# A change to a kernel

A Trainium2 kernel in Tile for eight cores. Each change is traced through the code before it is run; then its result is given, and at the end why.

## The inputs

From the reference program:

~~~python
D_MODEL = 1024
BATCH = 1
SEQ = 128
DEPTH = 1
DEC_BATCH = 1
DEC_SEQ = 512
PAST_LEN = 128
GRID_W = 64
N_HEADS = 8
QK_NOPE = 64
QK_ROPE = 32
V_HEAD = 64
Q_LORA = 256
KV_LORA = 128
ROPE_AXIS = QK_ROPE // 2
ROPE_BASE = 10000.0
ATTN_SCALE = (QK_NOPE + QK_ROPE) ** -0.5
Q_BLOCK = 128
D_CONV = D_MODEL
CONV_W = 3
N_GROUPS = 4
EXP_PER_GROUP = 8
N_EXPERTS = N_GROUPS * EXP_PER_GROUP
TOP_K = 2
D_EXPERT = 256
EPS = 1e-6
IN_COLS = 3 * D_CONV + Q_LORA + KV_LORA + QK_ROPE + 2 * D_MODEL
kernel_name = "hybrid_dit_conv_mla_hmoe_step"
_drawn_inputs = setup_float32
def setup_float32(seed: int = 0) -> dict:
    key = jax.random.key(0)
    ks = jax.random.split(key, 32)
    f32 = jnp.float32
    def nrm(k, shape, scale):
        return jax.random.normal(k, shape, f32) * scale
    def gain(k, shape):
        return 1.0 + 0.05 * jax.random.normal(k, shape, f32)
    L = DEPTH
    return {
        'x_prompt': nrm(ks[0], (BATCH, SEQ, D_MODEL), 1.0),
        'x_sample': nrm(ks[1], (DEC_BATCH, DEC_SEQ, D_MODEL), 1.0),
        'cache_ckv': nrm(ks[2], (DEC_BATCH, DEPTH, PAST_LEN, KV_LORA), 1.0),
        'cache_krope': nrm(ks[3], (DEC_BATCH, DEPTH, PAST_LEN, QK_ROPE), 1.0),
        'c': nrm(ks[4], (DEC_BATCH, D_MODEL), 1.0),
        'c_ctx': nrm(ks[5], (D_MODEL,), 1.0),
        'norm1': gain(ks[6], (L, D_MODEL)),
        'w_ada': nrm(ks[7], (L, D_MODEL, 6 * D_MODEL), D_MODEL ** -0.5),
        'b_ada': nrm(ks[8], (L, 6 * D_MODEL), 0.02),
        'w_in': nrm(ks[9], (L, D_MODEL, IN_COLS), D_MODEL ** -0.5),
        'conv_w': nrm(ks[10], (L, CONV_W, D_CONV), CONV_W ** -0.5),
        'w_conv_out': nrm(ks[11], (L, D_CONV, D_MODEL), D_CONV ** -0.5),
        'q_norm': gain(ks[12], (L, Q_LORA)),
        'w_uq': nrm(ks[13], (L, Q_LORA, N_HEADS * (QK_NOPE + QK_ROPE)), Q_LORA ** -0.5),
        'kv_norm': gain(ks[14], (L, KV_LORA)),
        'w_ukv': nrm(ks[15], (L, KV_LORA, N_HEADS * (QK_NOPE + V_HEAD)), KV_LORA ** -0.5),
        'w_o': nrm(ks[16], (L, N_HEADS * V_HEAD, D_MODEL), (N_HEADS * V_HEAD) ** -0.5),
        'w_mix_out': nrm(ks[17], (L, D_MODEL, D_MODEL), D_MODEL ** -0.5),
        'norm2': gain(ks[18], (L, D_MODEL)),
        'w_grp': nrm(ks[19], (L, D_MODEL, N_GROUPS), D_MODEL ** -0.5),
        'w_exp': nrm(ks[20], (L, D_MODEL, N_EXPERTS), D_MODEL ** -0.5),
        'w_up': nrm(ks[21], (L, N_EXPERTS, D_MODEL, D_EXPERT), D_MODEL ** -0.5),
        'w_gate': nrm(ks[22], (L, N_EXPERTS, D_MODEL, D_EXPERT), D_MODEL ** -0.5),
        'w_down': nrm(ks[23], (L, N_EXPERTS, D_EXPERT, D_MODEL), D_EXPERT ** -0.5),
        'final_norm': gain(ks[24], (D_MODEL,)),
    }
def setup_float32(seed=0):
    import zlib
    import numpy as np
    out = dict(_drawn_inputs(seed))
    spreads = {}
    factors = {'cache_ckv': 3.464, 'cache_krope': 5.759, 'q_norm': 8.0}
    for name, (base, spread) in spreads.items():
        noise = np.random.default_rng([zlib.crc32(name.encode()), seed]).standard_normal(out[name].shape)
        drawn = base * np.exp(spread * noise) if base else spread * noise
        out[name] = __import__('jax').numpy.asarray(drawn.astype(out[name].dtype))
    for name, factor in factors.items():
        out[name] = (out[name] * factor).astype(out[name].dtype)
    return out
def setup_inputs():
    return {k: jnp.asarray(v).astype(jnp.bfloat16) for k, v in setup_float32(0).items()}
~~~

## The kernel

This version passes the check below. Parts that the changes do not touch are left out, as marked.

~~~python
import numpy as np
from concourse import mybir
import concourse.bass as bass
from concourse.kernels.custom_comms.mesh import tile_mesh_einops_device
from concourse.masks import make_identity
BF = mybir.dt.bfloat16
F32 = mybir.dt.float32
ACT = mybir.ActivationFunctionType
ALU = mybir.AluOpType
AX = mybir.AxisListType
G8 = [list(range(8))]
MESH = ("core_a", "core_b", "hbm")
EPS = 1e-6
SCALE = 96.0 ** -0.5
def input_shard_spec():
    return {
        "w_conv_out": (None, None, MESH),
        "w_o": (None, None, MESH),
        "w_uq": (None, None, MESH),
        "w_ukv": (None, None, MESH),
    }
def _tables():
# ... lines 23 to 46 left out
def kernel(tc, ins, outs):
    nc = tc.nc
    I32, U32, F16 = mybir.dt.int32, mybir.dt.uint32, mybir.dt.float16
    t_own, t_q, t_moe = _tables()
    d_own = nc.inline_tensor(t_own, name="rope_own")
    d_q = nc.inline_tensor(t_q, name="rope_q")
    d_moe = nc.inline_tensor(t_moe, name="moe_const")
    hd = nc.dram_tensor("h2_rows", [80, 8, 1024], BF)
    yd = nc.dram_tensor("y_rows", [640, 1024], BF)
    V, A, P = nc.vector, nc.scalar, nc.gpsimd
    class T:
        @staticmethod
        def matmul(*a, **kw):
            return tc.keep_in_program_order(nc.tensor.matmul(*a, **kw))
        @staticmethod
        def transpose(*a, **kw):
            return tc.keep_in_program_order(nc.tensor.transpose(*a, **kw))
    def mesh(out, in_, **kw):
        tile_mesh_einops_device(tc, out, in_, replica_groups=G8, **kw)
    with tc.sbuf_pool(name="sb", bufs=1) as sb, tc.psum_pool(name="ps", bufs=1) as pp:
        def S(shape, dt=BF, name=None, **kw):
            return sb.tile(shape, dt, name=name, **kw)
        def PB(name, dt=F32):
            return pp.tile([128, 1024], dt, name=name, tag="b2", bufs=3)
        def PS(name, dt=F32):
            return pp.tile([128, 512], dt, name=name, tag="b1", bufs=2)
        hist = []
        pin = tc.keep_in_program_order
        def behind(ins, prev):
            tc.add_manual_dep(ins.ins, prev.ins.name, mybir.DependencyInfo(mybir.DependencyClass.NoSync, mybir.DependencyReason.DATA), reason="issue order")
            return ins
        gate = [None]
        def load(dst, src, depth=3):
            d = nc.sync.dma_start(dst, src)
            if gate[0] is not None:
                tc.add_manual_dep(d.ins, gate[0].ins.name, mybir.DependencyInfo(mybir.DependencyClass.Sync, mybir.DependencyReason.DATA), reason="behind an exchange")
                gate[0] = None
            if len(hist) >= depth:
                tc.add_manual_dep(d.ins, hist[-depth].ins.name, mybir.DependencyInfo(mybir.DependencyClass.Sync, mybir.DependencyReason.DATA), reason="pace")
            hist.append(d)
            return d
        cr = S([16, 128], name="cr")
# ... lines 89 to 102 left out
        A.activation(tdum[:], mh[:], ACT.Tanh)
        def warm(n, big=False):
            pw = PB("pw") if big else PS("pw")
            for i in range(n):
                T.matmul(pw[:, 0:128], lhsT=ones[:], rhs=ones[:], start=True, stop=True)
        wa1 = S([128, 8, 256], name="wa1", tag="X9")
# ... lines 109 to 125 left out
        mc = S([128, 160], F32, name="mc")
        nc.sync.dma_start(mc[:], d_moe[:, :])
        wl = S([128, 8, 448], name="wl", tag="X6")
        for i in range(2):
            load(wl[:, 4 * i:4 * i + 4, 0:416], win[:, 4 * i:4 * i + 4, 3072:3488], 4)
        wcv = S([128, 3, 8, 128], name="wcv", tag="X7")
        for i in (1, 2, 0):
            for hf in range(2):
                load(wcv[:, i, 4 * hf:4 * hf + 4], win[:, 4 * hf:4 * hf + 4, bass.ds(pid * 128 + i * 1024, 128)])
        def rsqrt(y, ms):
            return P.tensor_tensor(y, ms, mh[0:y.shape[0], 0:y.shape[1]], ALU.pow)
        warm(28)
        pc = PS("pc", BF)
        T.transpose(pc[:, 0:16], cr[:], idb[0:16, 0:16])
        th = S([128, 16], F32, name="th")
        A.activation(th[:], pc[:, 0:16], ACT.Tanh, scale=0.5)
        sc32 = S([128, 16], F32, name="sc32")
        V.scalar_tensor_tensor(sc32[:], th[:], 1.0, pc[:, 0:16], ALU.add, ALU.mult)
        scT = S([128, 8, 4], name="scT")
        scv = sc32[:].rearrange("p (c k) -> p c k", c=2)
        schi = scT[:, :, 0:2].rearrange("p k c -> p c k")
        V.tensor_scalar(schi, scv, 0.5, None, ALU.mult)
        V.scalar_tensor_tensor(scT[:, :, 2:4].rearrange("p k c -> p c k"), scv, 0.5, schi, ALU.mult, ALU.subtract)
        def modpart(w, nm, tag, **kw):
            ps = PS(tag)
            for m in range(nm):
                for k in range(8):
                    T.matmul(ps[:, 4 * m:4 * m + 4], lhsT=w[:, k, m * 128:(m + 1) * 128], rhs=scT[:, k, :], start=(k == 0), stop=(k == 7))
            snd = S([128, nm * 4], F32, name=tag + "s")
            V.tensor_copy(snd[:], ps[:, 0:nm * 4])
            rcv = S([128, 8, nm * 4], F32, name=tag + "r")
            mesh(rcv[:], snd[:], repeat="R p f -> S p R f", **kw)
            return rcv
        def modsum(rcv, n, bias, name, prev=None):
            t = S([128, n, 2], F32, name=name)
            r4 = rcv[:].rearrange("p r (j c) -> p (r j) c", c=4)
            ins = V.tensor_tensor(t[:], r4[:, :, 0:2], r4[:, :, 2:4], ALU.add)
            if prev is not None:
                behind(ins, prev)
            V.tensor_tensor(t[:], t[:], bias.unsqueeze(2).broadcast_to([128, n, 2]), ALU.add)
            return t
        junk = S([128, 512], F32, name="junk")
        so = S([80, 2], F32, name="so")
        A.activation(junk[0:80, :], xo[:, 0:512], ACT.Square, scale=1.0 / 32, accum_out=so[:, 0:1])
        junk2 = S([80, 512], name="junk2", tag="tz")
        V.scalar_tensor_tensor(junk2[:], xo[:, 512:1024], 1.0 / 1024, xo[:, 512:1024], ALU.mult, ALU.mult, accum_out=so[:, 1:2])
        ro = S([80, 2], F32, name="ro")
        V.scalar_tensor_tensor(so[:, 0:1], so[:, 0:1], EPS, so[:, 1:2], ALU.add, ALU.add)
        rsqrt(ro[:, 0:1], so[:, 0:1])
        xon = S([80, 1024], F32, name="xon", tag="txon")
        A.activation(xon[:, 0:512], xo[:, 0:512], ACT.Copy, scale=ro[:, 0:1])
        V.tensor_scalar(xon[:, 512:1024], xo[:, 512:1024], ro[:, 0:1], None, ALU.mult)
        m1 = modpart(wa1, 2, "m1")
        pv = PS("pv", BF)
        T.transpose(pv[:, 0:128], vr[:], idb[:])
        vT = S([128, 128], F32, name="vT")
        V.tensor_copy(vT[:], pv[:, 0:128])
        pxo = PB("pxo")
        for k in range(8):
# ... lines 185 to 189 left out
        V.scalar_tensor_tensor(a1[:], mod1[:, 8:16, :], 1.0, vT[:, 48:56].unsqueeze(2).broadcast_to([128, 8, 2]), ALU.add, ALU.mult)
        def pyv(ps):
            return ps[:].rearrange("p (b f) -> p b f", b=2)[:, :, 0:320].rearrange("p b (k t) -> p b k t", k=4)
        hoT = S([128, 8, 80], name="hoT")
# ... lines 194 to 225 left out
        for i, src in enumerate((hoT, hoL)):
            for k in range(8):
                T.matmul(pl[0:80, 0:448], lhsT=src[:, k, :], rhs=wl[:, k, :], start=(i + k == 0), stop=(i + k == 8))
        sl = S([80, 2], F32, name="sl")
        A.activation(junk[0:80, 0:256], pl[0:80, 0:256], ACT.Square, scale=1.0 / 16, accum_out=sl[:, 0:1])
        A.activation(junk[0:80, 256:384], pl[0:80, 256:384], ACT.Square, scale=128.0 ** -0.5, accum_out=sl[:, 1:2])
        rl = S([80, 2], F32, name="rl")
        V.tensor_scalar(sl[:], sl[:], EPS, None, ALU.add)
        rl_i = rsqrt(rl[:], sl[:])
        lat = S([80, 512], F32, name="lat", tag="tlat")
        P.memset(lat[:, 384:448], 0.0)
        V.tensor_scalar(lat[:, 0:256], pl[0:80, 0:256], rl[:, 0:1], None, ALU.mult)
        V.tensor_scalar(lat[:, 256:384], pl[0:80, 256:384], rl[:, 1:2], None, ALU.mult)
        kt1 = S([80, 32], F32, name="kt1")
        kt2 = S([80, 32], F32, name="kt2")
# ... lines 241 to 251 left out
        gate[0] = V.tensor_tensor(latT[:], plt[:, 0:320].rearrange("p (b t) -> p b t", b=4), lgain[:].unsqueeze(2).broadcast_to([128, 4, 80]), ALU.mult)
# ... lines 253 to 273 left out
        def load_expert(g):
            for i, nm in enumerate(("w_gate", "w_up")):
                src = ins[nm][0, bass.ds(pid + g * 8, 1)].rearrange("o (k p) f -> (o p) k f", p=128)
                for hf in range(2):
                    load(wgu[:, g, i, 4 * hf:4 * hf + 4], src[:, 4 * hf:4 * hf + 4])
            src = ins["w_down"][0, bass.ds(pid + g * 8, 1)].rearrange("o (k p) d -> (o p) k d", p=128)
            for f in range(2):
                load(wdn[:, g, f], src[:, f])
# ... lines 282 to 286 left out
        warm(12)
        def proj(w, name, ps=None, ks=range(8)):
            ps = PB(name) if ps is None else ps
            for k in ks:
                T.matmul(ps[:, 0:512], lhsT=w[:, k, :], rhs=hT[:, :, k, 16:80], start=(k == 0), stop=(k == 7))
                T.matmul(ps[:, 512:640], lhsT=w[:, k, :], rhs=hT[:, :, k, 0:16], start=(k == 0), stop=(k == 7))
            return ps
        LO, HI = range(4), range(4, 8)
# ... lines 295 to 298 left out
        U = S([128, 644], F32, name="U", tag="f1")
# ... lines 300 to 302 left out
        V.tensor_tensor(U[:, 515:643], pu[:, 512:640], cg[:, 512:640], ALU.mult)
        qsw = wuq[:, :, 96:128].rearrange("p k (a h j) -> p k a h j", a=2, h=2)
        qrw = wuq[:, :, 64:96].rearrange("p k (a h j) -> p k a h j", a=2, h=2)
        for a in range(2):
            behind(P.tensor_scalar(qsw[:, :, a, 0, :], qrw[:, :, a, 1, :], -1.0, None, ALU.mult), rl_i)
            behind(P.tensor_copy(qsw[:, :, a, 1, :], qrw[:, :, a, 0, :]), rl_i)
        pct = PS("pct", BF)
        for b in range(2):
            T.transpose(pct[:, b * 128:(b + 1) * 128], cch[:, b * 128:(b + 1) * 128], idb[:])
# ... lines 312 to 336 left out
        oT = S([64, 640], name="oT")
        st = {}
        def s0(j):
            nk, k0 = (640, 0) if j < 4 else (128, 640)
            qs = slice(j * 128, (j + 1) * 128)
            pS = PB("pS")
            T.matmul(pS[:, 0:min(nk, 512)], lhsT=qa[:, qs], rhs=ka[:, k0:k0 + min(nk, 512)], start=True, stop=True)
            if nk > 512:
                T.matmul(pS[:, 512:640], lhsT=qa[:, qs], rhs=ka[:, 512:640], start=True, stop=True)
            mx = S([128, 4], F32, name="mx%d" % j)
            st["r", j] = V.tensor_reduce(mx[:, 0:1], pS[:, 0:nk], AX.X, ALU.max)
            V.tensor_scalar(mx[:, 1:2], mx[:, 0:1], -SCALE, None, ALU.mult)
            pn = S([128, 640], name="pn", tag="pn", bufs=2)
            A.activation(pn[:, 0:nk], pS[:, 0:nk], ACT.Exp, scale=SCALE, bias=mx[:, 1:2], accum_out=mx[:, 2:3])
            V.reciprocal(mx[:, 3:4], mx[:, 2:3])
            st[j] = (nk, k0, mx, pn)
        def s1(j):
            nk, k0, mx, pn = st[j]
            pt = pp.tile([128, 1024], BF, name="pt", tag="b1", bufs=2)
            for b in range(nk // 128):
                T.transpose(pt[:, b * 128:(b + 1) * 128], pn[:, b * 128:(b + 1) * 128], idb[:])
            pT = S([128, 640], name="pT", tag="pT", bufs=2)
            if j % 2:
                A.activation(pT[:, 0:nk], pt[:, 0:nk], ACT.Copy)
            else:
                V.tensor_copy(pT[:, 0:nk], pt[:, 0:nk])
            st[j] = (nk, k0, mx, pT)
        def s2(j):
            nk, k0, mx, pT = st[j]
            po = PS("po")
            for b in range(nk // 128):
                T.matmul(po[:, 0:64], lhsT=pT[:, b * 128:(b + 1) * 128], rhs=va[:, k0 // 128 + b, :], start=(b == 0), stop=(b == nk // 128 - 1))
            on = S([128, 64], name="on", tag="on", bufs=2)
            V.tensor_scalar(on[:], po[:, 0:64], mx[:, 3:4], None, ALU.mult)
            st[j] = on
        def s3(j):
            pot = PS("pot", BF)
            T.transpose(pot[0:64, 0:128], st[j][:], idb[:])
            st["o"] = V.tensor_copy(oT[:, j * 128:(j + 1) * 128], pot[0:64, 0:128])
        def z_out(pbg):
            z = S([128, 640], name="z", tag="tz")
            V.tensor_tensor(z[:, 0:512], pbg[:, 0:512], cv[:, 1:513], ALU.mult)
            V.tensor_tensor(z[:, 512:640], pbg[:, 512:640], cv[:, 515:643], ALU.mult)
            za = S([128, 8, 640], name="za", tag="X1")
            mesh(za[:], z[:], repeat="R p f -> S p R f")
            return za
        tg = S([128, 2, 640], F32, name="tg", tag="X7")
        def gate_out(i, ps):
            A.activation(tg[:, i, :], ps[:, 0:640], ACT.Tanh, scale=0.5)
        cv = S([128, 644], F32, name="cv", tag="f2")
        cs = S([128, 2, 642], F32, name="cs", tag="X6")
        A.activation(cv[:, 1:643], U[:, 1:643], ACT.Copy, scale=vT[:, 76:77])
        for i in range(2):
            A.activation(cs[:, i], U[:, 2 * i:642 + 2 * i], ACT.Copy, scale=vT[:, 75 + 2 * i:76 + 2 * i])
            P.tensor_tensor(cv[:, 1:643], cv[:, 1:643], cs[:, i], ALU.add)
        pf = {}
        def fill(w, name, q):
            if q == 0:
                pf[name] = PB(name)
            proj(w, name, pf[name], range(2 * q, 2 * q + 2))
        def fb(q):
            fill(wcv[:, 0], "pbg", q)
        def fg(i, q):
            fill(wg[:, i], "pg%d" % i, q)
            if q == 3:
                gate_out(i, pf["pg%d" % i])
        s0(0)
        s0(1)
        fb(0)
        fb(1)
        s1(0)
        s0(2)
# ... lines 409 to 427 left out
        s3(2)
        m2 = modpart(wa2, 4, "m2", stream="side")
        s2(4)
        s3(3)
        fg(1, 0)
        s3(4)
        oa = S([64, 8, 640], name="oa", tag="X3")
        mesh(oa[:], oT[:], repeat="R p f -> S p R f")
        mod2 = modsum(m2, 32, vT[:, 16:48], "mod2", st["o"])
        a2 = S([128, 8, 2], F32, name="a2")
        V.scalar_tensor_tensor(a2[:], mod2[:, 16:24, :], 1.0, vT[:, 56:64].unsqueeze(2).broadcast_to([128, 8, 2]), ALU.add, ALU.mult)
        def expand(src, mul, name):
            t = S([128, 8, 80], F32, name=name)
            for c, lo, hi in ((1, 0, 16), (0, 16, 80)):
                A.activation(t[:, :, lo:hi], src[:, :, c:c + 1].broadcast_to([128, 8, hi - lo]), ACT.Copy, scale=mul)
            return t
        g1e = expand(mod2[:, 0:8, :], 0.5, "g1e")
        s2e = expand(mod2[:, 8:16, :], 1.0, "s2e")
        a2e = expand(a2[:], 1.0, "a2e")
# ... lines 447 to 454 left out
        V.scalar_tensor_tensor(yc[:], tg[:, 0, :], 1.0, pyc[:, 0:640], ALU.add, ALU.mult)
        def natural(src, dst, nm):
            pn_ = PB(nm)
            for k in range(8):
                T.transpose(pn_[0:80, k * 128:(k + 1) * 128], src[:, k, :], idf[:])
            A.activation(dst, pn_[0:80, :], ACT.Copy)
# ... lines 461 to 479 left out
        s2n = S([80, 1024], F32, name="s2n", tag="X8")
# ... lines 481 to 486 left out
        V.tensor_copy(swr[:], psw[0:80, 0:36])
        natural(s2e, s2n[:], "pg2")
        ckp = S([128, 2, 128], name="ckp")
        for b in range(2):
            P.tensor_copy(ckp[:, b, :].rearrange("p (r t) -> p r t", r=8), la[:, :, 2 + b, 0:16])
        pck = PS("pck", BF)
        for b in range(2):
            T.transpose(pck[:, b * 128:(b + 1) * 128], ckp[:, b, :], idb[:])
        cko = S([128, 256], name="cko")
        V.tensor_copy(cko[:], pck[:, 0:256])
        nc.sync.dma_start(outs[2][0, 0], cko[:, 0:128])
        nc.sync.dma_start(outs[3][0, 0], cko[:, 192:224])
        x2 = S([128, 8, 80], F32, name="x2", tag="X9")
        tb = S([128, 8, 80], name="tb")
        sq = S([128, 8, 80], name="sq")
        t2 = S([128, 8, 80], F32, name="t2", tag="f2")
        for b in range(2):
            bs = slice(4 * b, 4 * b + 4)
            py = PS("py")
            for j in range(4):
                for k in range(8):
                    T.matmul(py[:, j * 80:j * 80 + 80], lhsT=wmx[:, k, (4 * b + j) * 128:(4 * b + j + 1) * 128], rhs=ma[:, k, :], start=(k == 0), stop=(k == 7))
            V.tensor_tensor(x2[:, bs, :], py[:, 0:320].rearrange("p (k t) -> p k t", k=4), g1e[:, bs, :], ALU.mult)
            V.tensor_tensor(x2[:, bs], x2[:, bs], xoT[:, bs], ALU.add)
            x2_i = A.activation(sq[:, bs], x2[:, bs], ACT.Square, scale=1.0 / 32)
        for b in range(2):
            bs = slice(4 * b, 4 * b + 4)
            pin(V.tensor_tensor(t2[:, bs], x2[:, bs], a2e[:, bs], ALU.mult))
            behind(A.activation(tb[:, bs], t2[:, bs], ACT.Copy), x2_i)
        pr = PS("pr")
        for k in range(8):
            T.matmul(pr[0:80, 0:1], lhsT=sq[:, k, :], rhs=ones[:, 0:1], start=(k == 0), stop=(k == 7))
        plg = PS("plg")
        for k in range(8):
            T.matmul(plg[0:80, 0:36], lhsT=tb[:, k, :], rhs=wr[:, k, :], start=(k == 0), stop=(k == 7))
        pt2 = PB("pt2")
        for k in range(8):
            T.transpose(pt2[0:80, k * 128:(k + 1) * 128], t2[:, k, :], idf[:])
        r2 = S([80, 2], F32, name="r2")
# ... lines 526 to 533 left out
        ml = S([80, 32], F32, name="ml")
        V.tensor_tensor(ml[:].rearrange("p (g e) -> p g e", g=4), lg[:, 4:36].rearrange("p (g e) -> p g e", g=4), gmk[:].unsqueeze(2).broadcast_to([80, 4, 8]), ALU.add)
        t8 = S([80, 8], F32, name="t8")
        V.max(t8[:], ml[:])
        msend = S([80, 8, 4], F32, name="msend")
        V.tensor_scalar(msend[:].rearrange("p e g -> p g e"), ml[:].rearrange("p (g e) -> p g e", g=4), t8[:, 1:2], None, ALU.is_ge)
        CA = S([80, 12, 4], F32, name="CA")
        P.memset(CA[:, 0:4], 0.0)
        mk = CA[:, 4:12]
        mesh(mk, msend[:], rearrange="R p S f -> S p R f", stream="side")
        hn = S([80, 1024], name="hn", tag="X6")
        for b in range(2):
            bs = slice(512 * b, 512 * b + 512)
            gate[0] = pin(V.scalar_tensor_tensor(hn[:, bs], pt2[0:80, bs], r2[:, 1:2], s2n[:, bs], ALU.mult, ALU.add))
        mesh(hd[:, :, :], hn[:], repeat="R p f -> S p R f")
        load_expert(3)
        ngm = S([80, 1], F32, name="ngm")
        V.tensor_scalar(ngm[:], gm[:], -1.0, None, ALU.mult)
        ge = S([80, 4], F32, name="ge")
        gs = S([80, 1], F32, name="gs")
        A.activation(ge[:], lg[:, 0:4], ACT.Exp, bias=ngm[:], accum_out=gs[:])
        dl = S([80, 1], F32, name="dl")
        V.tensor_tensor(dl[:], t8[:, 0:1], t8[:, 1:2], ALU.subtract)
        w1 = S([80, 1], F32, name="w1")
        A.activation(w1[:], dl[:], ACT.Tanh, scale=0.5)
        pgi = S([80, 1], F32, name="pgi")
        wgt2 = S([80, 2], F32, name="wgt2")
        i8 = S([80, 8], U32, name="i8")
        i8f = S([80, 2], F32, name="i8f")
        c1 = S([80, 2, 32], F32, name="c1")
        wsum = S([80, 8], F32, name="wsum")
        dg = S([80, 8, 80], name="dg")
        def combine_weights():
            pin(V.reciprocal(pgi[:], gs[:]))
            pin(V.max_index(i8[:], t8[:], ml[:]))
            V.tensor_copy(i8f[:], i8[:, 0:2])
            V.tensor_scalar(w1[:], w1[:], 0.5, 0.5, ALU.mult, ALU.add)
            V.tensor_scalar(wgt2[:, 0:1], w1[:], pgi[:], None, ALU.mult)
            V.tensor_tensor(wgt2[:, 1:2], pgi[:], wgt2[:, 0:1], ALU.subtract)
            for j in range(2):
                V.tensor_scalar(c1[:, j], mc[0:80, 112:144], i8f[:, j:j + 1], wgt2[:, j:j + 1], ALU.is_equal, ALU.mult)
            V.tensor_reduce(wsum[:], c1[:].rearrange("p j (g e) -> p e (j g)", g=4), AX.X, ALU.add)
            for r in range(8):
                V.tensor_scalar(dg[:, r, :], idb[0:80, 0:80], wsum[:, r:r + 1], None, ALU.mult)
        x2n = S([80, 1024], F32, name="x2n", tag="X5")
        fge = S([128, 8, 80], F32, name="fge", tag="f4")
        V.tensor_copy(fge[:], vT[:, 64:72].unsqueeze(2).broadcast_to([128, 8, 80]))
        natural(g2e, gfn[:, 0], "pg2")
        natural(fge, gfn[:, 1], "pfg")
        natural(x2, x2n[:], "px2")
        CB = S([80, 12, 4], F32, name="CB")
        CC = S([80, 12, 4], F32, name="CC")
        P.memset(CB[:, 0:4], 0.0)
        P.memset(CC[:, 0:4], 0.0)
        iot = S([80, 640], F16, name="iot")
        P.iota(iot[:], [[1, 640]], base=1, channel_multiplier=0, allow_small_or_imprecise_dtypes=True)
        idw = S([80, 8, 2], F16, name="idw")
        P.tensor_copy(idw[:], mc[0:80, 80:96].rearrange("p (c r) -> p r c", c=2))
        tot = S([80, 4], F32, name="tot")
        V.tensor_reduce(tot[:], mk.rearrange("p r g -> p g r"), AX.X, ALU.add)
        ppos = PS("ppos")
        T.matmul(ppos[0:80, 0:4], lhsT=mc[0:80, 0:80], rhs=tot[:], start=True, stop=True)
        T.matmul(ppos[:, 4:8], lhsT=onf[:], rhs=tot[:], start=True, stop=True)
        V.tensor_tensor(CB[:, 4:12], CA[:, 4:12], CA[:, 3:11], ALU.add)
        V.tensor_tensor(CC[:, 4:12], CB[:, 4:12], CB[:, 2:10], ALU.add)
        V.tensor_tensor(CB[:, 4:12], CC[:, 4:12], CC[:, 0:8], ALU.add)
        qs1 = S([80, 8, 4], F32, name="qs1")
        V.tensor_tensor(qs1[:], CB[:, 3:11], ppos[0:80, 0:4].unsqueeze(1).broadcast_to([80, 8, 4]), ALU.add)
        qs = S([80, 5, 8], F32, name="qs")
        V.scalar_tensor_tensor(qs[:, 0:4].rearrange("p g r -> p r g"), qs1[:], 1.0, mk, ALU.add, ALU.mult)
        oh = S([80, 5, 8, 128], F16, name="oh", tag="X3")
        hg = S([128, 5, 1024], name="hg", tag="X2")
        hy = S([128, 2, 4, 1024], name="hy", tag="X4")
        hgT, ysc = hy[:, 0], hy[:, 1]
        scats = []
        hrows = hd[:, :, :].rearrange("p r f -> (p r) f")
        ppid = PS("ppid")
        def index(c, j, q, ps):
            V.tensor_tensor(oh[:, c], iot[:, j * 128:(j + 1) * 128].unsqueeze(1).broadcast_to([80, 8, 128]), q.unsqueeze(2).broadcast_to([80, 8, 128]), ALU.is_equal)
            for r in range(8):
                T.matmul(ps, lhsT=oh[:, c, r, :], rhs=idw[:, r, :], start=(r == 0), stop=(r == 7))
            nm = "%d_%d" % (c, j)
            ix = S([128, 2], U32, name="ix" + nm)
            V.tensor_tensor(ix[:], ps[:, 0:2], mc[:, 96:98], ALU.add)
            gat = P.indirect_dma_start(hg[:, c, :], None, hrows, bass.IndirectOffsetOnAxis(ap=ix[:, 0:1], axis=0), bounds_check=639, oob_is_err=False)
            return ix, gat
        def a1_rows(c):
            b = c % 4
            pt = pp.tile([128, 1024], BF, name="pt", tag="b1", bufs=2)
            for k in range(8):
                T.transpose(pt[:, k * 128:(k + 1) * 128], hg[:, c, k * 128:(k + 1) * 128], idb[:])
            V.tensor_copy(hgT[:, b, 0:512], pt[:, 0:512])
            A.activation(hgT[:, b, 512:1024], pt[:, 512:1024], ACT.Copy)
        def a2_up(c, wgu_k):
            b = c % 4
            pgu = PB("pgu")
            for k in range(8):
                T.matmul(pgu[:, 0:512], lhsT=hgT[:, b, k * 128:(k + 1) * 128], rhs=wgu_k(k), start=(k == 0), stop=(k == 7))
            eth = S([128, 256], F32, name="eth", tag="eth", bufs=2)
            A.activation(eth[:], pgu[:, 0:256], ACT.Tanh, scale=0.5)
            V.scalar_tensor_tensor(eth[:], eth[:], 1.0, pgu[:, 0:256], ALU.add, ALU.mult)
            ea = S([128, 256], name="ea", tag="ea", bufs=2)
            V.scalar_tensor_tensor(ea[:], eth[:], 0.5, pgu[:, 256:512], ALU.mult, ALU.mult)
            return ea
        def b1_mid(ea):
            pa = PS("pa", BF)
            for f in range(2):
                T.transpose(pa[:, f * 128:(f + 1) * 128], ea[:, f * 128:(f + 1) * 128], idb[:])
            eT = S([128, 256], name="eT", tag="eT", bufs=2)
            V.tensor_copy(eT[:], pa[:, 0:256])
            return eT
        def b2_down(c, eT, ix, wdn_f, last):
            b = c % 4
            for hf in range(2):
                py_ = PB("py_")
                for f in range(2):
                    T.matmul(py_[:, 0:512], lhsT=eT[:, f * 128:(f + 1) * 128], rhs=wdn_f(f, hf), start=(f == 0), stop=(f == 1))
                if hf == 0:
                    A.activation(ysc[:, b, 0:512], py_[:, 0:512], ACT.Copy)
                else:
                    V.tensor_copy(ysc[:, b, 512:1024], py_[:, 0:512])
            sc = P.indirect_dma_start(yd[:, :], bass.IndirectOffsetOnAxis(ap=ix[:, 1:2], axis=0), ysc[:, b, :], None, bounds_check=639, oob_is_err=False)
            if not last:
                for o in scats:
                    tc.declare_no_dep(sc.ins, o.ins, reason="disjoint rows")
                scats.append(sc)
        def wg_of(g):
            return lambda k: wgu[:, g, :, k, :]
        def wd_of(g):
            return lambda f, hf: wdn[:, g, f, hf * 512:(hf + 1) * 512]
        wg_fl = lambda k: wgu[:, bass.ds(fexp, 1), :, k, :].rearrange("p o c f -> p (o c) f")
        wd_fl = lambda f, hf: wdn[:, bass.ds(fexp, 1), f, hf * 512:(hf + 1) * 512].rearrange("p o d -> p (o d)")
        idx = [index(0, 0, qs[:, 0], ppid[:, 0:2])]
        warm(24, True)
        idx.append(index(1, 0, qs[:, 1], ppid[:, 4:6]))
        warm(24, True)
        fl = S([128, 5, 4], F32, name="fl")
        fs = S([128, 4], F32, name="fs")
        V.tensor_tensor(fl[:, 0], ppos[:, 4:8], mc[:, 102:106], ALU.add)
        V.tensor_reduce(fs[:, 0:1], fl[:, 0], AX.X, ALU.max)
        V.tensor_scalar(fl[:, 1], fl[:, 0], fs[:, 0:1], None, ALU.is_equal)
        xi = S([1, 2], I32, name="xi")
        V.tensor_tensor(fl[:, 2], fl[:, 1], mc[:, 106:110], ALU.mult)
        V.tensor_reduce(fs[:, 1:2], fl[:, 2], AX.X, ALU.add)
        V.tensor_copy(xi[:, 0:1], fs[0:1, 1:2])
        idx.append(index(2, 0, qs[:, 2], ppid[:, 8:10]))
        a1_rows(0)
        idx.append(index(3, 0, qs[:, 3], ppid[:, 12:14]))
        eas, eTs = {}, {}
        eas[0] = a2_up(0, wg_of(0))
        a1_rows(1)
        V.tensor_tensor(qs1[:], qs[:, 0:4].rearrange("p g r -> p r g"), fl[0:80, 1].unsqueeze(1).broadcast_to([80, 8, 4]), ALU.mult)
        V.tensor_reduce(qs[:, 4].unsqueeze(2), qs1[:], AX.X, ALU.add)
        idx.append(index(4, 1, qs[:, 4], ppid[:, 16:18]))
        fexp = None
        for c in range(1, 6):
            if c == 4:
                fexp = nc.tensor.value_load(xi[0:1, 0:1], min_val=0, max_val=3)
            if c < 5:
                eas[c] = a2_up(c, wg_of(c) if c < 4 else wg_fl)
            eTs[c - 1] = b1_mid(eas[c - 1])
            if c < 4:
                a1_rows(c + 1)
            b2_down(c - 1, eTs[c - 1], idx[c - 1][0], wd_of(c - 1) if c < 5 else wd_fl, False)
            if c == 1:
                combine_weights()
        V.scalar_tensor_tensor(fl[:, 3], fl[:, 1], -128.0, ppos[:, 4:8], ALU.mult, ALU.add)
        V.tensor_scalar(fl[:, 4], fl[:, 3], 128.5, None, ALU.is_gt)
        for j in (2, 3, 4):
            V.scalar_tensor_tensor(fl[:, 4], fl[:, 3], 128.0 * j + 0.5, fl[:, 4], ALU.is_gt, ALU.add)
        V.tensor_tensor(fl[:, 2], fl[:, 4], mc[:, 98:102], ALU.mult)
        V.tensor_reduce(fs[:, 2:3], fl[:, 2], AX.X, ALU.add)
        V.tensor_copy(xi[:, 1:2], fs[0:1, 2:3])
        qo = S([80, 4, 8], F32, name="qo")
        V.scalar_tensor_tensor(qo[:], fl[0:80, 1].unsqueeze(2).broadcast_to([80, 4, 8]), -128.0, qs[:, 0:4], ALU.mult, ALU.add)
        code = nc.values_load(xi[0:1, 1:2], min_val=0, max_val=4096)
        with tc.If(code > 0):
            for g in range(4):
                for j in range(1, 5):
                    with tc.If((code // (8 ** g)) % 8 >= j):
                        ppx = PS("ppx")
                        ix, _ = index(g, j, qo[:, g], ppx[:, 0:2])
                        a1_rows(g)
                        b2_down(g, b1_mid(a2_up(g, wg_of(g))), ix, wd_of(g), True)
        y8 = S([80, 8, 1024], name="y8", tag="X4")
        mesh(y8[:], yd[:, :].rearrange("(p s) f -> p s f", s=8), rearrange="R p S f -> S p R f")
        warm(36, True)
        x3 = S([80, 1024], F32, name="x3", tag="txon")
        s3 = S([80, 8], F32, name="s3")
# ... lines 723 to 746 left out
~~~

## The check

Each version is built for the chip and then run in the instruction-level simulator with its race detector on. The run must end, and the outputs must be finite and agree with the reference within bounds. A version can fail by a data race, a semaphore race, a deadlock, NaN or inf, wrong values, a read of memory that it has not written, or a refusal by the build. The simulator fills memory that was never written with NaN and refuses most reads of bytes that still belong to an earlier tile. Tile gives a tile its slot at its first write; tiles of one tag take their slots in the order in which the code first writes them, while other ready work may be reordered; a deadlock over slots is found when the kernel is built.

## Change 1, to the kernel above

~~~diff
--- before.py
+++ after.py
@@ -53,14 +53,21 @@
     d_moe = nc.inline_tensor(t_moe, name="moe_const")
     hd = nc.dram_tensor("h2_rows", [80, 8, 1024], BF)
     yd = nc.dram_tensor("y_rows", [640, 1024], BF)
-    V, A, P = nc.vector, nc.scalar, nc.gpsimd
-    class T:
-        @staticmethod
-        def matmul(*a, **kw):
-            return tc.keep_in_program_order(nc.tensor.matmul(*a, **kw))
-        @staticmethod
-        def transpose(*a, **kw):
-            return tc.keep_in_program_order(nc.tensor.transpose(*a, **kw))
+    class InOrder:
+        def __init__(self, engine):
+            self.engine, self.last = engine, None
+        def __getattr__(self, name):
+            fn = getattr(self.engine, name)
+            def call(*a, **kw):
+                one = fn(*a, **kw)
+                if InOrder.on:
+                    if self.last is not None:
+                        tc.add_manual_dep(one.ins, self.last.ins.name, mybir.DependencyInfo(mybir.DependencyClass.NoSync, mybir.DependencyReason.DATA), reason="program order")
+                    self.last = one
+                return one
+            return call
+    InOrder.on = True
+    V, A, P, T = (InOrder(e) for e in (nc.vector, nc.scalar, nc.gpsimd, nc.tensor))
     def mesh(out, in_, **kw):
         tile_mesh_einops_device(tc, out, in_, replica_groups=G8, **kw)
     with tc.sbuf_pool(name="sb", bufs=1) as sb, tc.psum_pool(name="ps", bufs=1) as pp:
@@ -71,10 +78,6 @@
         def PS(name, dt=F32):
             return pp.tile([128, 512], dt, name=name, tag="b1", bufs=2)
         hist = []
-        pin = tc.keep_in_program_order
-        def behind(ins, prev):
-            tc.add_manual_dep(ins.ins, prev.ins.name, mybir.DependencyInfo(mybir.DependencyClass.NoSync, mybir.DependencyReason.DATA), reason="issue order")
-            return ins
         gate = [None]
         def load(dst, src, depth=3):
             d = nc.sync.dma_start(dst, src)
@@ -134,6 +137,22 @@
                 load(wcv[:, i, 4 * hf:4 * hf + 4], win[:, 4 * hf:4 * hf + 4, bass.ds(pid * 128 + i * 1024, 128)])
         def rsqrt(y, ms):
             return P.tensor_tensor(y, ms, mh[0:y.shape[0], 0:y.shape[1]], ALU.pow)
+        def modpart(w, nm, tag, **kw):
+            ps = PS(tag)
+            for m in range(nm):
+                for k in range(8):
+                    T.matmul(ps[:, 4 * m:4 * m + 4], lhsT=w[:, k, m * 128:(m + 1) * 128], rhs=scT[:, k, :], start=(k == 0), stop=(k == 7))
+            snd = S([128, nm * 4], F32, name=tag + "s")
+            V.tensor_copy(snd[:], ps[:, 0:nm * 4])
+            rcv = S([128, 8, nm * 4], F32, name=tag + "r")
+            mesh(rcv[:], snd[:], repeat="R p f -> S p R f", **kw)
+            return rcv
+        def modsum(rcv, n, bias, name):
+            t = S([128, n, 2], F32, name=name)
+            r4 = rcv[:].rearrange("p r (j c) -> p (r j) c", c=4)
+            V.tensor_tensor(t[:], r4[:, :, 0:2], r4[:, :, 2:4], ALU.add)
+            V.tensor_tensor(t[:], t[:], bias.unsqueeze(2).broadcast_to([128, n, 2]), ALU.add)
+            return t
         warm(28)
         pc = PS("pc", BF)
         T.transpose(pc[:, 0:16], cr[:], idb[0:16, 0:16])
@@ -146,24 +165,6 @@
         schi = scT[:, :, 0:2].rearrange("p k c -> p c k")
         V.tensor_scalar(schi, scv, 0.5, None, ALU.mult)
         V.scalar_tensor_tensor(scT[:, :, 2:4].rearrange("p k c -> p c k"), scv, 0.5, schi, ALU.mult, ALU.subtract)
-        def modpart(w, nm, tag, **kw):
-            ps = PS(tag)
-            for m in range(nm):
-                for k in range(8):
-                    T.matmul(ps[:, 4 * m:4 * m + 4], lhsT=w[:, k, m * 128:(m + 1) * 128], rhs=scT[:, k, :], start=(k == 0), stop=(k == 7))
-            snd = S([128, nm * 4], F32, name=tag + "s")
-            V.tensor_copy(snd[:], ps[:, 0:nm * 4])
-            rcv = S([128, 8, nm * 4], F32, name=tag + "r")
-            mesh(rcv[:], snd[:], repeat="R p f -> S p R f", **kw)
-            return rcv
-        def modsum(rcv, n, bias, name, prev=None):
-            t = S([128, n, 2], F32, name=name)
-            r4 = rcv[:].rearrange("p r (j c) -> p (r j) c", c=4)
-            ins = V.tensor_tensor(t[:], r4[:, :, 0:2], r4[:, :, 2:4], ALU.add)
-            if prev is not None:
-                behind(ins, prev)
-            V.tensor_tensor(t[:], t[:], bias.unsqueeze(2).broadcast_to([128, n, 2]), ALU.add)
-            return t
         junk = S([128, 512], F32, name="junk")
         so = S([80, 2], F32, name="so")
         A.activation(junk[0:80, :], xo[:, 0:512], ACT.Square, scale=1.0 / 32, accum_out=so[:, 0:1])
@@ -172,10 +173,10 @@
         ro = S([80, 2], F32, name="ro")
         V.scalar_tensor_tensor(so[:, 0:1], so[:, 0:1], EPS, so[:, 1:2], ALU.add, ALU.add)
         rsqrt(ro[:, 0:1], so[:, 0:1])
+        m1 = modpart(wa1, 2, "m1")
         xon = S([80, 1024], F32, name="xon", tag="txon")
         A.activation(xon[:, 0:512], xo[:, 0:512], ACT.Copy, scale=ro[:, 0:1])
         V.tensor_scalar(xon[:, 512:1024], xo[:, 512:1024], ro[:, 0:1], None, ALU.mult)
-        m1 = modpart(wa1, 2, "m1")
         pv = PS("pv", BF)
         T.transpose(pv[:, 0:128], vr[:], idb[:])
         vT = S([128, 128], F32, name="vT")
@@ -231,7 +232,7 @@
         A.activation(junk[0:80, 256:384], pl[0:80, 256:384], ACT.Square, scale=128.0 ** -0.5, accum_out=sl[:, 1:2])
         rl = S([80, 2], F32, name="rl")
         V.tensor_scalar(sl[:], sl[:], EPS, None, ALU.add)
-        rl_i = rsqrt(rl[:], sl[:])
+        rsqrt(rl[:], sl[:])
         lat = S([80, 512], F32, name="lat", tag="tlat")
         P.memset(lat[:, 384:448], 0.0)
         V.tensor_scalar(lat[:, 0:256], pl[0:80, 0:256], rl[:, 0:1], None, ALU.mult)
@@ -304,8 +305,8 @@
         qsw = wuq[:, :, 96:128].rearrange("p k (a h j) -> p k a h j", a=2, h=2)
         qrw = wuq[:, :, 64:96].rearrange("p k (a h j) -> p k a h j", a=2, h=2)
         for a in range(2):
-            behind(P.tensor_scalar(qsw[:, :, a, 0, :], qrw[:, :, a, 1, :], -1.0, None, ALU.mult), rl_i)
-            behind(P.tensor_copy(qsw[:, :, a, 1, :], qrw[:, :, a, 0, :]), rl_i)
+            P.tensor_scalar(qsw[:, :, a, 0, :], qrw[:, :, a, 1, :], -1.0, None, ALU.mult)
+            P.tensor_copy(qsw[:, :, a, 1, :], qrw[:, :, a, 0, :])
         pct = PS("pct", BF)
         for b in range(2):
             T.transpose(pct[:, b * 128:(b + 1) * 128], cch[:, b * 128:(b + 1) * 128], idb[:])
@@ -344,7 +345,7 @@
             if nk > 512:
                 T.matmul(pS[:, 512:640], lhsT=qa[:, qs], rhs=ka[:, 512:640], start=True, stop=True)
             mx = S([128, 4], F32, name="mx%d" % j)
-            st["r", j] = V.tensor_reduce(mx[:, 0:1], pS[:, 0:nk], AX.X, ALU.max)
+            V.tensor_reduce(mx[:, 0:1], pS[:, 0:nk], AX.X, ALU.max)
             V.tensor_scalar(mx[:, 1:2], mx[:, 0:1], -SCALE, None, ALU.mult)
             pn = S([128, 640], name="pn", tag="pn", bufs=2)
             A.activation(pn[:, 0:nk], pS[:, 0:nk], ACT.Exp, scale=SCALE, bias=mx[:, 1:2], accum_out=mx[:, 2:3])
@@ -372,7 +373,7 @@
         def s3(j):
             pot = PS("pot", BF)
             T.transpose(pot[0:64, 0:128], st[j][:], idb[:])
-            st["o"] = V.tensor_copy(oT[:, j * 128:(j + 1) * 128], pot[0:64, 0:128])
+            V.tensor_copy(oT[:, j * 128:(j + 1) * 128], pot[0:64, 0:128])
         def z_out(pbg):
             z = S([128, 640], name="z", tag="tz")
             V.tensor_tensor(z[:, 0:512], pbg[:, 0:512], cv[:, 1:513], ALU.mult)
@@ -383,12 +384,6 @@
         tg = S([128, 2, 640], F32, name="tg", tag="X7")
         def gate_out(i, ps):
             A.activation(tg[:, i, :], ps[:, 0:640], ACT.Tanh, scale=0.5)
-        cv = S([128, 644], F32, name="cv", tag="f2")
-        cs = S([128, 2, 642], F32, name="cs", tag="X6")
-        A.activation(cv[:, 1:643], U[:, 1:643], ACT.Copy, scale=vT[:, 76:77])
-        for i in range(2):
-            A.activation(cs[:, i], U[:, 2 * i:642 + 2 * i], ACT.Copy, scale=vT[:, 75 + 2 * i:76 + 2 * i])
-            P.tensor_tensor(cv[:, 1:643], cv[:, 1:643], cs[:, i], ALU.add)
         pf = {}
         def fill(w, name, q):
             if q == 0:
@@ -400,8 +395,20 @@
             fill(wg[:, i], "pg%d" % i, q)
             if q == 3:
                 gate_out(i, pf["pg%d" % i])
+        cv = S([128, 644], F32, name="cv", tag="f2")
+        cs = S([128, 2, 642], F32, name="cs", tag="X6")
+        def conv_tap(i):
+            if i == 1:
+                A.activation(cv[:, 1:643], U[:, 1:643], ACT.Copy, scale=vT[:, 76:77])
+                return
+            c = cs[:, i // 2]
+            A.activation(c, U[:, i:642 + i], ACT.Copy, scale=vT[:, 75 + i:76 + i])
+            P.tensor_tensor(cv[:, 1:643], cv[:, 1:643], c, ALU.add)
         s0(0)
+        conv_tap(1)
         s0(1)
+        conv_tap(0)
+        conv_tap(2)
         fb(0)
         fb(1)
         s1(0)
@@ -433,7 +440,7 @@
         s3(4)
         oa = S([64, 8, 640], name="oa", tag="X3")
         mesh(oa[:], oT[:], repeat="R p f -> S p R f")
-        mod2 = modsum(m2, 32, vT[:, 16:48], "mod2", st["o"])
+        mod2 = modsum(m2, 32, vT[:, 16:48], "mod2")
         a2 = S([128, 8, 2], F32, name="a2")
         V.scalar_tensor_tensor(a2[:], mod2[:, 16:24, :], 1.0, vT[:, 56:64].unsqueeze(2).broadcast_to([128, 8, 2]), ALU.add, ALU.mult)
         def expand(src, mul, name):
@@ -489,6 +496,8 @@
         ckp = S([128, 2, 128], name="ckp")
         for b in range(2):
             P.tensor_copy(ckp[:, b, :].rearrange("p (r t) -> p r t", r=8), la[:, :, 2 + b, 0:16])
+        fge = S([128, 8, 80], F32, name="fge", tag="X5")
+        P.tensor_copy(fge[:], vT[:, 64:72].unsqueeze(2).broadcast_to([128, 8, 80]))
         pck = PS("pck", BF)
         for b in range(2):
             T.transpose(pck[:, b * 128:(b + 1) * 128], ckp[:, b, :], idb[:])
@@ -508,11 +517,11 @@
                     T.matmul(py[:, j * 80:j * 80 + 80], lhsT=wmx[:, k, (4 * b + j) * 128:(4 * b + j + 1) * 128], rhs=ma[:, k, :], start=(k == 0), stop=(k == 7))
             V.tensor_tensor(x2[:, bs, :], py[:, 0:320].rearrange("p (k t) -> p k t", k=4), g1e[:, bs, :], ALU.mult)
             V.tensor_tensor(x2[:, bs], x2[:, bs], xoT[:, bs], ALU.add)
-            x2_i = A.activation(sq[:, bs], x2[:, bs], ACT.Square, scale=1.0 / 32)
+            A.activation(sq[:, bs], x2[:, bs], ACT.Square, scale=1.0 / 32)
         for b in range(2):
             bs = slice(4 * b, 4 * b + 4)
-            pin(V.tensor_tensor(t2[:, bs], x2[:, bs], a2e[:, bs], ALU.mult))
-            behind(A.activation(tb[:, bs], t2[:, bs], ACT.Copy), x2_i)
+            (V.tensor_tensor(t2[:, bs], x2[:, bs], a2e[:, bs], ALU.mult))
+            A.activation(tb[:, bs], t2[:, bs], ACT.Copy)
         pr = PS("pr")
         for k in range(8):
             T.matmul(pr[0:80, 0:1], lhsT=sq[:, k, :], rhs=ones[:, 0:1], start=(k == 0), stop=(k == 7))
@@ -544,7 +553,7 @@
         hn = S([80, 1024], name="hn", tag="X6")
         for b in range(2):
             bs = slice(512 * b, 512 * b + 512)
-            gate[0] = pin(V.scalar_tensor_tensor(hn[:, bs], pt2[0:80, bs], r2[:, 1:2], s2n[:, bs], ALU.mult, ALU.add))
+            gate[0] = (V.scalar_tensor_tensor(hn[:, bs], pt2[0:80, bs], r2[:, 1:2], s2n[:, bs], ALU.mult, ALU.add))
         mesh(hd[:, :, :], hn[:], repeat="R p f -> S p R f")
         load_expert(3)
         ngm = S([80, 1], F32, name="ngm")
@@ -564,8 +573,8 @@
         wsum = S([80, 8], F32, name="wsum")
         dg = S([80, 8, 80], name="dg")
         def combine_weights():
-            pin(V.reciprocal(pgi[:], gs[:]))
-            pin(V.max_index(i8[:], t8[:], ml[:]))
+            (V.reciprocal(pgi[:], gs[:]))
+            (V.max_index(i8[:], t8[:], ml[:]))
             V.tensor_copy(i8f[:], i8[:, 0:2])
             V.tensor_scalar(w1[:], w1[:], 0.5, 0.5, ALU.mult, ALU.add)
             V.tensor_scalar(wgt2[:, 0:1], w1[:], pgi[:], None, ALU.mult)
@@ -576,8 +585,6 @@
             for r in range(8):
                 V.tensor_scalar(dg[:, r, :], idb[0:80, 0:80], wsum[:, r:r + 1], None, ALU.mult)
         x2n = S([80, 1024], F32, name="x2n", tag="X5")
-        fge = S([128, 8, 80], F32, name="fge", tag="f4")
-        V.tensor_copy(fge[:], vT[:, 64:72].unsqueeze(2).broadcast_to([128, 8, 80]))
         natural(g2e, gfn[:, 0], "pg2")
         natural(fge, gfn[:, 1], "pfg")
         natural(x2, x2n[:], "px2")
@@ -707,6 +714,7 @@
         qo = S([80, 4, 8], F32, name="qo")
         V.scalar_tensor_tensor(qo[:], fl[0:80, 1].unsqueeze(2).broadcast_to([80, 4, 8]), -128.0, qs[:, 0:4], ALU.mult, ALU.add)
         code = nc.values_load(xi[0:1, 1:2], min_val=0, max_val=4096)
+        InOrder.on = False
         with tc.If(code > 0):
             for g in range(4):
                 for j in range(1, 5):
@@ -715,6 +723,8 @@
                         ix, _ = index(g, j, qo[:, g], ppx[:, 0:2])
                         a1_rows(g)
                         b2_down(g, b1_mid(a2_up(g, wg_of(g))), ix, wd_of(g), True)
+        InOrder.on = True
+        V.last = A.last = P.last = T.last = None
         y8 = S([80, 8, 1024], name="y8", tag="X4")
         mesh(y8[:], yd[:, :].rearrange("(p s) f -> p s f", s=8), rearrange="R p S f -> S p R f")
         warm(36, True)
~~~

### Trace

1. The diff, hunk by hunk.
 - Engine wrappers: `InOrder` around vector, scalar, gpsimd and tensor. Each call adds a NoSync edge from the engine's previous wrapped instruction. It replaces class `T`, which pinned tensor only.
 - `pin` and `behind` removed.
 - `modpart`, `modsum` moved up; `prev` dropped. Tags `m1`, `m2` (PSUM `b1`).
 - `m1 = modpart(wa1, 2, "m1")` moved ahead of the `xon` writes.
 - `rl_i`, `st["r", j]`, `st["o"]` dropped.
 - Convolution split into `conv_tap(1)`, `conv_tap(0)`, `conv_tap(2)` amid `s0(0)`, `s0(1)`; tags `f2`, `X6`, reading `U` and `vT`.
 - `fge` written earlier, on `P` rather than `V`, tag `X5` instead of `f4`.
 - `x2_i`, `pin` wrappers stripped in the h2 part and in `combine_weights`.
 - `InOrder.on` off around `tc.If`, `last` cleared afterwards.

2. Wrapper mechanics. `__getattr__` runs only for names not found, so `self.engine`, `self.last` and class attribute `on` resolve directly. `call` returns `one`, so `gate[0].ins.name`, `sc.ins` and `o.ins` still work. `nc.tensor.value_load` and `nc.values_load` bypass the wrapper. Inside the `tc.If` blocks no edges are made, and `last = None` prevents an edge from before the blocks to after them. Closed mechanically.

3. Moved helpers. `modpart` reads `scT` as a closure at call time; `scT` is assigned before `m1 = modpart(...)`. `modsum` is called after `vT` exists. `m1`'s copy now precedes the `xon` half on `V`; its inputs, `wa1` and `scT`, do not come from `xon`. Closed.

4. Convolution taps. Old: `cs[:, i]`, `U[:, 2 * i:642 + 2 * i]`, scale columns 75 and 77. New for i = 0: `cs[:, 0]`, `U[:, 0:642]`, column 75. For i = 2: `cs[:, 1]`, `U[:, 2:644]`, column 77. For i = 1: `U[:, 1:643]`, column 76, which is written first. Same values, and `cv` is written before `P` adds into it. Fp32 SBUF operands are legal on GpSimd. Closed.

5. `fge` on `X5`. `P.tensor_copy` reads `vT` in SBUF and writes SBUF, so no PSUM operand is given to GpSimd. Does `x2n`, also `X5`, take the slot before `fge` is read? `x2n` is first written by the copy in `natural(x2, x2n[:], "px2")`, after `natural(fge, ...)`, so its slot wait points backwards. `fge` is 8*80*4 = 2560 bytes per partition, and `x2n` is 4096, so the tag does not grow through it. Who held `X5` before is in left-out lines; that part is not settled here.

6. Now the main effect: `V`, `A` and `P` cannot run later text early. A slot wait that depends on a reader further down the text was harmless when that reader could be hoisted. Question: is there a PSUM tile whose last read stands after the first write of a tile that needs its slot? Tag `b1` has `bufs=2`, shared by `PS(...)` and by the `pt` tiles.

7. The index section by hand. `ppos = PS("ppos")` is written by two matmuls: `T.matmul(ppos[0:80, 0:4], ...)` and `T.matmul(ppos[:, 4:8], ...)`. It takes one `b1` slot. `ppid = PS("ppid")` is first written by the `index(0, 0, qs[:, 0], ppid[:, 0:2])` matmuls and takes the other. Both `b1` slots are now held. The `warm(24, True)` calls use `PB`, tag `b2`, and do not touch `b1`.

8. Next `b1` tile: `a1_rows(0)` makes `pt = pp.tile([128, 1024], BF, name="pt", tag="b1", bufs=2)`, first written by `T.transpose(pt[:, ...], hg[:, c, ...], idb[:])`. It stands after `index(2, ...)` and before `index(3, ...)`. It needs `ppos` or `ppid` released.

9. Can `ppid` be released? Its later accessors are `index(3, 0, qs[:, 3], ppid[:, 12:14])` and `index(4, 1, qs[:, 4], ppid[:, 16:18])`, whose matmuls are on `T` behind the transposes of `a1_rows(0)`. `T` is in program order before and after the change. So `ppid` cannot be released before those transposes.

10. Can `ppos` be released? Its readers are:
 - `qs1[:]` from `ppos[0:80, 0:4]`, before the index calls;
 - `V.tensor_tensor(fl[:, 0], ppos[:, 4:8], mc[:, 102:106], ALU.add)`, before `index(2)`;
 - `V.scalar_tensor_tensor(fl[:, 3], fl[:, 1], -128.0, ppos[:, 4:8], ALU.mult, ALU.add)`, after the whole `for c in range(1, 6)` loop.
 
 The last one needs only `fl[:, 1]` and `ppos` as data. `fl[:, 1]` is computed before `a1_rows(0)`. In the version before the change nothing pinned it behind the loop, so it could issue before `pt` was needed and release the slot. That accounts for the earlier pass.

11. After the change the `V` chain is: ... `fl[:, 2]`, `fs[:, 1:2]`, `xi`, the `index(2)` compare and add, then `V.tensor_copy(hgT[:, b, 0:512], pt[:, 0:512])` of `a1_rows(0)`, then much of the loop, then the `fl[:, 3]` read. Each edge is a manual dependency on `self.last`, so `fl[:, 3]` cannot precede the `hgT` copy.

12. The cycle. The `pt` transposes wait for the release of `ppos`. That release waits for the `fl[:, 3]` read. The read stands behind the `hgT` copy on `V`. The copy reads `pt`, so it waits for the transposes. Does any third slot break it? `bufs=2` on both definitions of the tag, and `b2` is a separate tag with its own slots. Does the `tc.If` off-switch reach this? `InOrder.on = False` comes after the `fl[:, 3]` line, so its edge exists. The cycle stands on every schedule.

13. Remaining places, briefly. The `h2` block: `t2` is written before `tb` on the in-order engines, with data edges kept by Tile. `gate[0]` still holds an instruction. `combine_weights` changes order only. No fault of values appears among them.

14. Weighing. The certain fault is the slot cycle over `b1` between `ppos`, `ppid` and the first expert `pt`. It does not depend on timing, and a deadlock over slots is found when the kernel is built, before any run. The unseen `X5` predecessor could only add another wait. Forecast: the build finds a deadlock.

Verdict before the run: it deadlocks (chance of passing: 3 in 100).

### Result

The version deadlocked.

~~~text
concourse.bass_interp.DeadlockException: Deadlock detected!
Tile xfa_2595 (needed by I-2605, InstRemoteDMABroadcastHostgenTriggerAnt from custom_comms/mesh.py::135) is waiting for a slot of tag 'XW' of pool 'sb' (bufs=1); all of that tag's slots are held by wgu_419.
Tile pt_1224 (needed by I-1225, InstMatmult from kernel.py::62) is waiting for a slot of tag 'b1' of pool 'ps' (bufs=2); all of that tag's slots are held by ppid_1122, ppos_1109.
If the tiles on a line above must be live at the same time, raise bufs= for their tag or give some of them another tag.
Core 0, ins I-1226, InstMatmult from kernel.py::62 deadlocked waiting for instruction I-1225, InstMatmult from kernel.py::62 to start in instruction I-1226
Core 0, ins I-1227, InstMatmult from kernel.py::62 deadlocked waiting for instruction I-1226, InstMatmult from kernel.py::62 to start in instruction I-1227
Core 0, ins I-1229, InstMatmult from kernel.py::62 deadlocked waiting for instruction I-1228, InstMatmult from concourse/kernels/
~~~

## Trying a fix

Step 12 found it: `pt_1224` (I-1225, `b1`, bufs=2) waits on `ppid_1122` and `ppos_1109`. The `XW` wait on `wgu_419` likely follows. The cut tail names I-1226 to I-1229. `InOrder` set it off; the repair tried reads `ppos` for `fl[:, 3]` before `a1_rows(0)`.

~~~diff
--- before.py
+++ after.py
@@ -684,4 +684,5 @@
         V.tensor_reduce(fs[:, 1:2], fl[:, 2], AX.X, ALU.add)
         V.tensor_copy(xi[:, 0:1], fs[0:1, 1:2])
+        V.scalar_tensor_tensor(fl[:, 3], fl[:, 1], -128.0, ppos[:, 4:8], ALU.mult, ALU.add)
         idx.append(index(2, 0, qs[:, 2], ppid[:, 8:10]))
         a1_rows(0)
@@ -705,5 +706,4 @@
             if c == 1:
                 combine_weights()
-        V.scalar_tensor_tensor(fl[:, 3], fl[:, 1], -128.0, ppos[:, 4:8], ALU.mult, ALU.add)
         V.tensor_scalar(fl[:, 4], fl[:, 3], 128.5, None, ALU.is_gt)
         for j in (2, 3, 4):
~~~

The last read of `ppos` now stands before the first `pt`, needs only `fl[:, 1]` and `ppos`, and frees one `b1` slot while `ppid` keeps the other through `index(4, 1, ...)`. Later `pt` and `pa` tiles then wait only for earlier reads. `fl[:, 3]` has its own row, so values and space stay. What remains is a second cycle in left-out lines after the `tc.If`, which the first one may have hidden. Chance of passing: 89 in 100.

The patched version passed the check.

The pass confirms that moving the `fl[:, 3]` read of `ppos` ahead of `a1_rows(0)` cures the fault for the check; the patched version was not run on a chip. The `XW` wait also went; calling it a consequence was a guess at left-out lines, now borne out. The patch keeps the whole change and adds no edge, only another place in the `V` chain. Copying `ppos[:, 4:8]` to SBUF there, for the late line to read, is another place to mend.

## Why change 1 failed

The deciding rule is that a slot is freed only after its tile's last accessor. It is a rule of the tile allocator, not of the chip. Before the change `V` was not chained as a whole and this read was not pinned. It needed only `fl[:, 1]` and `ppos`, so it could issue before the first expert `pt` and free the slot.

On a chip. The build stops while the instructions are being ordered, so no program exists and nothing reaches a chip.

The trace in hindsight. Steps 7 to 12 decided the verdict, and they hold.

Step 5 left the earlier holder of `X5` open because its lines are left out. The patched version keeps `fge` on `X5` and passes, so that doubt closes for the check.

Step 10's account of the earlier pass, an early `fl[:, 3]`, is an inference that no run tested directly, though moving that line forward in the text was enough to pass. The `XW` wait was not foreseen; it went with the same patch.

To carry over. When a change puts every instruction of an engine in program order, look in each tag, in SBUF as in PSUM, for tiles whose last reader stands after the first write of a later tile that needs their slot; such a reader may have been freeing the slot only by being issued early. It closes a cycle if the new order puts that reader behind an instruction that waits, directly or through others, for that first write.
